# A change to a kernel

A Trainium2 kernel in raw Bass. Each change is traced through the code before it is run; then its result is given, and at the end why.

## The inputs

From the reference program:

~~~python
D_MODEL = 1024
BATCH = 1
SEQ = 256
DEPTH = 1
CHUNK = 64
MEM_LEN = 256
FOX_HEADS = 8
FOX_HEAD_DIM = 64
FOX_WIDTH = FOX_HEADS * FOX_HEAD_DIM
POOL_WIDTH = D_MODEL - FOX_WIDTH
POOL_WINDOWS = (2, 4, 8, 16)
POOL_GROUPS = len(POOL_WINDOWS)
POOL_GROUP_DIM = POOL_WIDTH // POOL_GROUPS
IN_COLS = 3 * FOX_WIDTH + POOL_WIDTH + FOX_HEADS
MEM_HEADS = 4
MEM_HEAD_DIM = 128
MEM_WIDTH = MEM_HEADS * MEM_HEAD_DIM
D_FF = ((-(-8 * D_MODEL // 3) + 255) // 256) * 256
Q_BLOCK = 128
EPS = 1e-6
DEPTH_2 = 2
N_A_LAYERS = DEPTH_2 // 2
N_B_LAYERS = DEPTH_2 - N_A_LAYERS
HEAD_DIM = 64
N_HEADS = D_MODEL // (2 * HEAD_DIM)
D_FF_2 = 2816
CONV_WIDTH = 3
NORM_EPS = 1e-6
_drawn_inputs = setup_inputs
def setup_inputs(seed=0):
    out = dict(first_inputs(seed))
    for name, value in second_inputs(seed + 1).items():
        if name != "x":
            out[name + "_2"] = value
    return out
def setup_inputs(seed=0):
    import zlib
    import numpy as np
    out = dict(_drawn_inputs(seed))
    spreads = {}
    factors = {'g_q_fox': 3.135,
     'g_k_fox': 3.151,
     'g_mem_q': 6.713,
     'g_mem_kv': 4.337,
     'g_q_mem': 6.553,
     'g_k_mem': 6.325,
     'g_ffn': 5.26,
     'kv_norm_g_2': 28.392,
     'attn_subln_g_2': 39.512,
     'norm_g_2': 6.601,
     'attn_lambda_2': 8.0}
    for name, (base, spread) in spreads.items():
        noise = np.random.default_rng([zlib.crc32(name.encode()), seed]).standard_normal(out[name].shape)
        drawn = base * np.exp(spread * noise) if base else spread * noise
        out[name] = __import__('jax').numpy.asarray(drawn.astype(out[name].dtype))
    for name, factor in factors.items():
        out[name] = (out[name] * factor).astype(out[name].dtype)
    return out
~~~

## The kernel

This version passes the check below. Parts that the changes do not touch are left out, as marked.

~~~python
import math
from contextlib import ExitStack
import numpy as np
import concourse.bass as bass
from concourse import mybir
F32 = mybir.dt.float32
F32R = mybir.dt.float32r
ALU = mybir.AluOpType
ACT = mybir.ActivationFunctionType
AX = mybir.AxisListType
P = 128
S = 256
TOKS = S // P
D = 1024
KD = D // P
HALF = 512
FOX_H, FOX_DH = 8, 64
MEM_H, MEM_DH = 4, 128
DIFF_H, DIFF_DH = 8, 64
FF = 2816
FJ = FF // 256
WINDOWS = (2, 4, 8, 16)
EPS = 1e-6
NEG = -1.0e37
RING = 3
UNIT = 2048
U_IN, U_MEMKV, U_OUT, U_MQ, U_MO = 0, 8, 12, 16, 18
U_FFN = (20, 53, 102, 135, 184)
# ... lines 29 to 37 stand in the diff
TD = {}
_x = _t = 0
for _n, _c in XT_ORDER:
    XT[_n], TD[_n] = _x, _t
    if _n == "cout":
        _x += _c
    else:
        _x += TOKS * _c
        _t += TOKS * _c // 2
CHUNKS = dict(XT_ORDER)
ST = {n: i for i, n in enumerate(["h0", "mem", "h1", "h2", "h3", "y0", "h4", "y1", "h5", "y2", "h6", "y3",
                                  "h7", "y4", "h8", "y5"])}
MEAN = {n: 4.0 if n in ("y0", "y2", "y3", "y5") else 1.0 for n in ST}
H_UP = {n: i for i, n in enumerate(["mq", "ffn0", "ffn1", "cin", "ffn2", "ffn3", "q", "ffn4", "out"])}
def h_ready(reader, t, half):
    return 4 * H_UP[reader] + 2 * t + half + 1
G_N2, G_CONV, G_ROWS1 = 0, 96, 120
G_MIX, G_MEMKV, G_MEMQ, G_FFN, G_KV, G_POOL, G_SUB, G_QF, G_KF, G_QM, G_KM = (
    120, 128, 136, 144, 152, 160, 164, 165, 166, 167, 168)
G_ROWS2 = 49
G_ONE = 169
def n2(layer, i):
    return G_N2 + (layer * 6 + i) * KD
def build(nc, a, out):
    lambda_init = 0.8 - 0.6 * math.exp(-0.3)
    SUB_M = 1.0 / (1.0 - lambda_init) ** 2
    slopes = [2.0 ** (-8.0 * (h + 1) / DIFF_H) for h in range(DIFF_H)]
    ctx = ExitStack()
    with ctx:
# ... lines 67 to 157 left out
        PAIR = [(B[0], B[1]), (B[2], B[3]), (B[4], B[5])]
# ... lines 159 to 167 left out
        w_hi, w_lo, w_used = sem("w_hi_written"), sem("w_lo_written"), sem("w_unit_used")
# ... lines 169 to 223 left out
        def _(sp):
            def load(u, slot, parts):
                if not (isinstance(u, int) and u < RING):
                    sp.wait_ge(w_lo, u - RING + 1)
                for dst, src in parts:
                    sp.dma_start(dst, src).then_inc(w_loaded[slot], 16)
# ... lines 230 to 233 left out
            def ffn(u0, w_gu, w_dn):
                gu = w_gu.rearrange("(k p) f -> p k f", p=P)
                def up(j, u, slot, k0):
                    r = raw[slot][:, :].rearrange("p (k c) -> p k c", k=4)
                    load(u, slot, [(r[:, :, 0:256], gu[:, k0:k0 + 4, bass.ds(j * 256, 256)]),
                                   (r[:, :, 256:512], gu[:, k0:k0 + 4, bass.ds(j * 256 + FF, 256)])])
                def down(j, u, slot):
                    rows = w_dn[bass.ds(j * 256, 256), :].rearrange("(k p) f -> p k f", p=P)
                    load(u, slot, [(raw[slot][:, D * k:D * k + D], rows[:, k, :]) for k in range(2)])
                up(0, u0, u0 % RING, 0)
                up(0, u0 + 1, (u0 + 1) % RING, 4)
                def step(i):
                    up(i + 1, u0 + 2 + 3 * i, (u0 + 2) % RING, 0)
                    up(i + 1, u0 + 3 + 3 * i, (u0 + 3) % RING, 4)
                    down(i, u0 + 4 + 3 * i, (u0 + 4) % RING)
                with sp.Fori(0, FJ - 2) as i:
                    step(i)
                step(FJ - 2)
                down(FJ - 1, u0 + 32, (u0 + 32) % RING)
            def k_groups(u0, w, cols):
                for g, col in enumerate(cols):
                    k_unit(u0 + 2 * g, w, 0, col)
                    k_unit(u0 + 2 * g + 1, w, 4, col)
# ... lines 257 to 263 left out
            ffn(U_FFN[0], a["w_gate_up"][0], a["w_down"][0])
            ffn(U_FFN[1], a["ffn_w_gu_2"][0, 0], a["ffn_w_down_2"][0, 0])
            k_groups(U_CIN, a["conv_w_in_2"][0], (0, 1024, 2048, 1536, 2560, 512))
            k_groups(U_COUT, a["conv_w_out_2"][0], (0, 512))
            ffn(U_FFN[2], a["ffn_w_gu_2"][0, 1], a["ffn_w_down_2"][0, 1])
            ffn(U_FFN[3], a["ffn_w_gu_2"][1, 0], a["ffn_w_down_2"][1, 0])
# ... lines 270 to 276 left out
            ffn(U_FFN[4], a["ffn_w_gu_2"][1, 1], a["ffn_w_down_2"][1, 1])
# ... lines 278 to 284 left out
        def _(pool):
# ... lines 286 to 384 left out
            pool.wait_ge(w_used, U_COUT + 4)
# ... lines 386 to 391 left out
            pool.wait_ge(w_used, U_FFN[3] + 32)
# ... lines 393 to 395 left out
            row_stat("y3")
            post_gain(4, 1, 3)
            row_stat("h7")
            pool.wait_ge(ht, 2 * HT_KD + 4)
            pool.wait_ge(rstd, 2 * ST["h7"] + 2)
            pool.memset(qz_g[1][DIFF_DH:P, 0], 0.0).then_inc(qz_ok, 1)
            pool.wait_ge(qz_ok, 5)
            pool.memset(qz_g[1][0:DIFF_DH, 1], 0.0).then_inc(qz_ok, 1)
            pool.wait_ge(qz_ok, 6)
            for p in range(4):
                c = slice(4 * p, 4 * p + 4)
                l0 = lsum[:, 8 * p:8 * p + 8].rearrange("p (h c t) -> p c t h", c=2, t=2)[:, 0]
                pool.wait_ge(at_e, D_E + 8 * (p + 1))
                e = epsl[:, c].rearrange("p (t h) -> p t h", t=2)
                link(pool.tensor_tensor(e, l0, l0, ALU.mult))
                pool.tensor_scalar(epsl[:, c], epsl[:, c], SUB_M * EPS, 0.0, ALU.mult, ALU.add).then_inc(eps_l, 1)
                pool.wait_ge(hn_sum, HN_D + p + 1)
                pool.tensor_tensor(HR[:, 4, c], HV[:, 4, c], mhalf[:, 0:4], ALU.pow).then_inc(hn_r, 1)
            row_stat("y4")
            post_gain(5, 1, 5)
            row_stat("h8")
            row_stat("y5")
        @block.scalar
        def _(act):
            act.dma_start(ident[:, :], a["c_ident"]).then_inc(in_id, 16)
            act.dma_start(grow2[0:8, :], a["g_mix"][0].rearrange("(k c) -> k c", c=P)).then_inc(in_xgain, 16)
            for t in range(TOKS):
                act.dma_start(h[:, t, :], a["x"][0, t * P:t * P + P, :]).then_inc(in_x[t], 16)
# ... lines 424 to 430 stand in the diff
            def split_at(*units):
                for u in units:
                    if u < UNITS:
                        split(u, u % RING, u // RING, home(u))
            def turned_hi(name, gain_cols, t, k0=0, k1=KD):
                for k in range(k0, min(k1, CHUNKS[name])):
                    if k % 2 == 0:
                        act.wait_ge(t_done, TD[name] + (t * CHUNKS[name] + k) // 2 + 1)
                    g = gain_cols(k)
                    act.activation(xhi[:, k, t * P:t * P + P], turn_banks(name)[k // 2][:, (k % 2) * P:(k % 2) * P + P], ACT.Copy,
                                   scale=gains[:, g:g + 1]).then_inc(xt_hi, 1)
            def tok_squares(stat, src, t, waits):
                for half in range(2):
                    if waits:
                        act.wait_ge(*waits[half])
                    if ST[stat] or half or t:
                        act.wait_ge(ssq, 4 * ST[stat] + 2 * t + half)
                    act.activation(junk[:, :], src(t, half), ACT.Square, scale=math.sqrt(MEAN[stat] / D),
                                   accum_out=SS[:, ST[stat], t, half:half + 1]).then_inc(ssq, 1)
            def h_squares(stat, reader, t):
                waits = [(in_x[t], 16)] * 2 if reader == "x" else [(h_up, h_ready(reader, t, half)) for half in range(2)]
                tok_squares(stat, lambda t, half: h[:, t, half * HALF:half * HALF + HALF], t, waits)
            def sum_squares(stat, reader, u_last, late_split=None, gain=0, pairs=PAIR, early=4):
                tok_squares(stat, lambda t, half: pairs[half][t][:, :], 0,
                            [(tok0_done, 2 * H_UP[reader] + half + 1) for half in range(2)])
                if late_split is not None:
                    split_at(*late_split)
                    turned_hi(reader, lambda k: gain + k, 0, 0, early)
                tok_squares(stat, lambda t, half: pairs[half][t][:, :], 1, [(w_used, u_last + 1)] * 2)
            def turned(name, gain_cols, u0, squares=lambda t: None, k0=0):
# ... lines 461 to 463 left out
                split_at(u0 + 2)
                squares(1)
            def evac(e, u_last, dst, pair, stat):
                act.wait_ge(w_used, u_last + 1)
# ... lines 468 to 475 left out
            def heads_out(n, dst, gain_col=None, scale=1.0, bank=T[0]):
                act.wait_ge(ht, 2 * n + 1)
                g = scale if gain_col is None else gains[:, gain_col:gain_col + 1]
# ... lines 479 to 501 left out
            def probs_out(r0, i, cols, bank=None):
# ... lines 503 to 505 left out
                src = T[i % 2] if bank is None else bank
# ... lines 507 to 555 left out
            for i in range(FOX_H):
# ... lines 557 to 562 left out
                elif i == 1:
# ... lines 564 to 566 left out
                elif i == 2:
# ... lines 568 to 572 left out
                elif i == 3:
                    mem_squares(1)
                    split_at(11)
                elif i == 4:
                    fill_evac(1, nat[:, 0, HALF:D], "mem")
                elif i == 5:
                    split_at(12)
                    head_square(2, nat[:, :, HALF:D], EV_MEMKV)
                elif i == 6:
                    split_at(13)
                    act.wait_ge(py_done, 1)
                    act.wait_ge(w_used, U_IN + 8)
# ... lines 585 to 602 left out
            for t in range(TOKS):
                act.wait_ge(*((w_used, U_MQ + 2) if t else (mq_tok0, 1)))
# ... lines 605 to 622 left out
            turned("mo", lambda k: G_ONE, U_MO)
            split_at(21)
            def kv_round_hi(r):
                t, k0 = r // 2, 4 * (r % 2)
                act.wait_ge(kv_t, r + 1)
                for j in range(4):
                    g = G_KV + k0 + j
                    ins = act.activation(yhi[:, k0 + j, t * P:t * P + P], T[1][:, j * P:j * P + P], ACT.Copy,
                                         scale=gains[:, g:g + 1])
                ins.then_inc(kv_hi, 1)
            def ffn(f, stat, reader, gain, k0=0, kv=False):
                u0 = U_FFN[f]
                v = u0 + 2
                turned(reader, lambda k: gain + k, u0, lambda t: h_squares(stat, reader, t), k0)
                def gate_of(j, u, pair):
                    act.wait_ge(w_used, u + 1)
                    if not (isinstance(j, int) and j == 0 and f == 0):
                        act.wait_ge(act_ok, 2 * (FJ * f + j))
                    for t in range(TOKS):
                        act.activation(gate[:, t, :], pair[t][:, 0:256], ACT.Silu,
                                       scale=RS[:, ST[stat], t:t + 1]).then_inc(gate_ok, 1)
                def act_out(j, hi=ahi[:, :]):
                    act.wait_ge(act_t, FJ * f + j + 1)
                    act.activation(hi, T[0][:, :], ACT.Copy).then_inc(act_hi, 1)
                split_at(u0 + 3)
                act.wait_ge(rstd, 2 * ST[stat] + 2)
                gate_of(0, u0 + 1, PAIR[0])
                def step(i, last=False, rounds=False):
                    split(v + 3 * i + 2, (v + 2) % RING, i + (v + 2) // RING)
                    act_out(i)
                    if rounds:
                        kv_round_hi(0)
                    split(v + 3 * i + 3, (v + 3) % RING, i + (v + 3) // RING)
                    gate_of(i + 1, v + 3 * i + 1, GU)
                    if rounds:
                        kv_round_hi(1)
                    if not (last and v + 3 * i + 4 >= UNITS):
                        split(v + 3 * i + 4, (v + 4) % RING, i + (v + 4) // RING)
                    if rounds:
                        kv_round_hi(2)
                if kv:
                    step(0, rounds=True)
                with act.Fori(1 if kv else 0, FJ - 2) as i:
                    step(i)
                step(FJ - 2, True)
                act_out(FJ - 1, last_hi)
                if kv:
                    kv_round_hi(3)
                split_at(u0 + 34)
            ffn(0, "h2", "ffn0", G_FFN)
            ffn(1, "h3", "ffn1", n2(0, 0))
            sum_squares("y0", "cin", U_FFN[1] + 32, (), n2(0, 2), early=8)
            turned("cin", lambda k: n2(0, 2) + k, U_CIN, lambda t: h_squares("h4", "cin", t), 8)
            def conv_evac(g):
                evac(EV_CIN + g, U_CIN + 2 * g + 1, conv_places[g][:, 0, :], PAIR[g % 3], "h4")
            def conv_u_out(p):
                act.wait_ge(conv_t, FEED_U[p])
                if p >= 2:
                    act.wait_ge(conv_c, p - 1)
                else:
                    act.wait_ge(pads_ok, 4)
                u = T[p % 2][:, :].rearrange("p (k t) -> p k t", k=2)
                act.activation(uT[:, 2 * p % 4:2 * p % 4 + 2, 2:2 + S], u, ACT.Copy)
                for k in (2 * p, 2 * p + 1):
                    ins = act.activation(convx[:, k, :], u[:, k % 2, :], ACT.Copy,
                                         scale=gains[:, G_CONV + 16 + k:G_CONV + 17 + k])
                ins.then_inc(conv_u, 1)
            def conv_hi(p):
                act.wait_ge(conv_x, p + 1)
                act.wait_ge(w_used, U_CIN + 11 if p < 2 else U_CIN + 12)
                act.activation(xhi[:, 2 * p:2 * p + 2, :], convx[:, 2 * p:2 * p + 2, :], ACT.Copy).then_inc(xt_hi, 2)
            split_at(U_CIN + 3)
            conv_evac(0)
            for g in (1, 2, 3):
                split_at(U_CIN + 2 * g + 2, U_CIN + 2 * g + 3)
# ... lines 698 to 700 left out
            split_at(U_CIN + 10)
            conv_u_out(1)
            split_at(U_CIN + 11)
# ... lines 704 to 713 left out
            sum_squares("y1", "ffn2", U_COUT + 3, (), n2(0, 4), early=8)
            ffn(2, "h5", "ffn2", n2(0, 4), k0=8)
            sum_squares("y2", "ffn3", U_FFN[2] + 32, (), n2(1, 0), early=8)
            ffn(3, "h6", "ffn3", n2(1, 0), 8, kv=True)
            sum_squares("y3", "q", U_FFN[3] + 32)
# ... lines 719 to 810 left out
            ffn(4, "h8", "ffn4", n2(1, 4), k0=8)
            sum_squares("y5", "out", U_FFN[4] + 32)
        @block.vector
        def _(dve):
# ... lines 815 to 819 left out
            def split(u, slot, to=None):
                dve.wait_ge(w_hi, u + 1)
                o = slot if to is None else to
                dve.tensor_tensor(wlo[o][:, :], raw[slot][:, :], whi[o][:, :].bitcast(F32), ALU.subtract)\
                    .then_inc(w_lo, 1)
            def split_at(*units):
                for u in units:
                    if u < UNITS:
                        split(u, u % RING, home(u))
# ... lines 829 to 837 left out
            def turned(name, gain_cols, u0, update=lambda t: None, late_split=None):
                update(0)
                if late_split == "before":
                    split_at(u0 + 1)
                turned_lo(name, gain_cols, 0, 0, 4)
                if late_split == "between":
                    split_at(u0 + 1)
# ... lines 845 to 847 left out
                split_at(u0 + 2)
            def evac(e, u_last, dst, pair, stat):
                dve.wait_ge(w_used, u_last + 1)
# ... lines 851 to 862 left out
            def heads_out(n, dst, gain_col=None, scale=1.0, bank=T[1]):
                dve.wait_ge(ht, 2 * n + 2)
                g = scale if gain_col is None else gains[:, gain_col:gain_col + 1]
                dve.tensor_scalar(dst, bank[:, :].rearrange("p (c t) -> p c t", c=2), g, None, ALU.mult)\
                    .then_inc(ht_d, 1)
            def h_update(reader, u_last, t, pairs=PAIR):
                for half in range(2):
                    dve.wait_ge(*((w_used, u_last + 1) if t else (tok0_done, 2 * H_UP[reader] + half + 1)))
                    part = h[:, t, half * HALF:half * HALF + HALF]
                    dve.tensor_tensor(part, part, pairs[half][t][:, :], ALU.add).then_inc(h_up, 1)
            def post_update(b, stat, reader, t, pairs=PAIR):
                if t == 0:
                    dve.wait_ge(post_in, 16 * (b + 1))
                else:
                    dve.wait_ge(h_up, h_ready(reader, 0, 1))
# ... lines 878 to 903 left out
            def fill_evac(unit, dst, stat):
                dve.wait_ge(w_used, unit + 1)
# ... lines 906 to 935 left out
            turned("x", lambda k: G_MIX + k, U_IN, late_split="between")
# ... lines 937 to 995 left out
            for i in range(FOX_H):
                if i == 0:
                    mem_round_lo(1)
                elif i == 1:
# ... lines 1000 to 1004 left out
                elif i == 1:
                    fill_evac(U_IN + 7, Z[:, 1, 1024:1536], "h0")
                    split_at(9)
                elif i == 2:
                    split_at(10)
                elif i == 3:
# ... lines 1011 to 1016 left out
                elif i == 4:
# ... lines 1018 to 1022 left out
                elif i == 5:
                    split_at(12)
                    head_sum(2, MEM_H, MEM_DH)
                elif i == 6:
# ... lines 1027 to 1078 left out
            turned("mo", lambda k: G_ONE, U_MO)
            def kv_round_lo(r):
                t, k0 = r // 2, 4 * (r % 2)
                dve.wait_ge(kv_hi, r + 1)
                for j in range(4):
                    g, x = G_KV + k0 + j, slice(t * P, t * P + P)
                    ins = dve.scalar_tensor_tensor(out=ylo[:, k0 + j, x], in0=T[1][:, j * P:j * P + P],
                                                   scalar=gains[:, g:g + 1], in1=yhi[:, k0 + j, x].bitcast(F32),
                                                   op0=ALU.mult, op1=ALU.subtract)
                ins.then_inc(kv_lo, 1)
            def ffn(f, stat, reader, gain, update=lambda t: None, late_split=None, kv=False):
                u0 = U_FFN[f]
                v = u0 + 2
                turned(reader, lambda k: gain + k, u0, update, late_split)
                def act_of(j, pair):
                    for t in range(TOKS):
                        dve.wait_ge(gate_ok, 2 * (FJ * f + j) + t + 1)
                        dve.scalar_tensor_tensor(out=actn[:, t, :], in0=pair[t][:, 256:512],
                                                 scalar=RS[:, ST[stat], t:t + 1], in1=gate[:, t, :],
                                                 op0=ALU.mult, op1=ALU.mult).then_inc(act_ok, 1)
                def act_out(j, hi=ahi[:, :], lo=alo[:, :]):
                    dve.wait_ge(act_hi, FJ * f + j + 1)
                    dve.tensor_tensor(lo, T[0][:, :], hi.bitcast(F32), ALU.subtract).then_inc(act_lo, 1)
                split_at(u0 + 3)
                dve.wait_ge(rstd, 2 * ST[stat] + 2)
                act_of(0, PAIR[0])
                def step(i, last=False, rounds=False):
                    split(v + 3 * i + 2, (v + 2) % RING)
                    act_out(i)
                    if rounds:
                        kv_round_lo(0)
                    split(v + 3 * i + 3, (v + 3) % RING)
                    act_of(i + 1, GU)
                    if rounds:
                        kv_round_lo(1)
                    if not (last and v + 3 * i + 4 >= UNITS):
                        split(v + 3 * i + 4, (v + 4) % RING)
                    if rounds:
                        kv_round_lo(2)
                if kv:
                    step(0, rounds=True)
                with dve.Fori(1 if kv else 0, FJ - 2) as i:
                    step(i)
                step(FJ - 2, True)
                act_out(FJ - 1, last_hi, last_lo)
                if kv:
                    kv_round_lo(3)
                split_at(u0 + 34)
            ffn(0, "h2", "ffn0", G_FFN, lambda t: h_update("ffn0", U_MO + 1, t),
                late_split="between")
            ffn(1, "h3", "ffn1", n2(0, 0), lambda t: h_update("ffn1", U_FFN[0] + 32, t))
            turned("cin", lambda k: n2(0, 2) + k, U_CIN, lambda t: post_update(0, "y0", "cin", t))
            def conv_evac(g):
                evac(EV_CIN + g, U_CIN + 2 * g + 1, conv_places[g][:, 1, :], PAIR[g % 3], "h4")
            def conv_taps(p):
                dve.wait_ge(conv_u, p + 1)
                for w in (1, 0):
                    for k in (2 * p, 2 * p + 1):
                        if w == 0 and k == 2 * p:
                            dve.wait_ge(dve_step, steps[0])
                        g = gains[:, G_CONV + 8 * w + k:G_CONV + 8 * w + k + 1]
                        ins = dve.scalar_tensor_tensor(out=convx[:, k, :], in0=uT[:, k % 4, w:w + S], scalar=g,
                                                       in1=convx[:, k, :], op0=ALU.mult, op1=ALU.add)
                    if w:
                        steps[0] += 1
                        ins.then_inc(dve_step, 1)
                ins.then_inc(conv_c, 1)
# ... lines 1146 to 1155 left out
            split_at(U_CIN + 3)
            conv_evac(0)
            for g in (1, 2, 3):
                split_at(U_CIN + 2 * g + 2, U_CIN + 2 * g + 3)
# ... lines 1160 to 1164 left out
            split_at(U_CIN + 10)
            conv_taps(1)
            conv_gate(0)
            split_at(U_CIN + 11)
# ... lines 1169 to 1181 left out
            ffn(2, "h5", "ffn2", n2(0, 4), lambda t: post_update(1, "y1", "ffn2", t))
            ffn(3, "h6", "ffn3", n2(1, 0), lambda t: post_update(2, "y2", "ffn3", t), kv=True)
# ... lines 1184 to 1300 left out
            ffn(4, "h8", "ffn4", n2(1, 4), lambda t: post_update(4, "y4", "ffn4", t, AO))
# ... lines 1302 to 1304 left out
        def _(pe):
            def turn(name, t, j, src, waits):
                for w in waits(t, j // 2):
                    pe.wait_ge(*w)
                if t:
                    pe.wait_ge(xt_lo, XT[name] + 2 * j + 2)
                for k in (2 * j, 2 * j + 1):
                    ins = pe.transpose(turn_banks(name)[j][:, (k % 2) * P:(k % 2) * P + P], src[:, t, k * P:k * P + P], ident[:, :])
                ins.then_inc(t_done, 1)
            def product(bank, s, c, k, t, first, last, hi=xhi, lo=xlo):
# ... lines 1315 to 1317 left out
                return pe.matmul(bank[:, :], hi[:, k, x], whi[s][:, c], start=False, stop=last)
            def columns(k):
                return slice(k % 4 * HALF, k % 4 * HALF + HALF)
            def k_unit(u, banks, k0, hi=xhi, lo=xlo):
# ... lines 1322 to 1325 left out
                ins.then_inc(w_used, 1)
# ... lines 1327 to 1329 left out
            def first_group(u, name, banks, src, waits, halves=False, tok0=None, turned=False, turn_at=(5, 7)):
                for j in range(0 if turned else 2 if halves else 4):
                    turn(name, 0, j, src, waits)
                for t in range(TOKS):
                    for k in range(KD):
                        if t == 0 and k % 4 == 0:
                            pe.wait_ge(w_lo, u + k // 4 + 1)
                        pe.wait_ge(xt_lo, XT[name] + t * KD + k + 1)
                        ins = product(banks[t], home(u + k // 4), columns(k), k, t, k == 0, k == KD - 1)
                        if t and k % 4 == 3:
                            ins.then_inc(w_used, 1)
                        if tok0 and t == 0 and k == KD - 1:
                            ins.then_inc(tok0, 1)
                        if halves and t == 0 and k == 3:
                            turn(name, 0, 2, src, waits)
                            turn(name, 0, 3, src, waits)
                        if t == 0 and k in turn_at:
                            turn(name, 1, 2 * turn_at.index(k), src, waits)
                            turn(name, 1, 2 * turn_at.index(k) + 1, src, waits)
            def last_group(u, banks):
                for t in range(TOKS):
                    for k in range(KD):
# ... lines 1352 to 1354 left out
                        if t and k % 4 == 3:
                            ins.then_inc(w_used, 1)
                        if t == 0 and k in (0, KD - 1):
                            ins.then_inc(tok0_done, 1)
            def h_waits(reader):
                return lambda t, half: [(h_up, h_ready(reader, t, half))]
# ... lines 1361 to 1382 left out
            def fill(n0, n1):
                for n in range(n0, n1):
# ... lines 1385 to 1391 left out
                    elif m == 0:
                        pe.wait_ge(ev_a, EV_P + g)
                    elif m == 4 and g:
# ... lines 1395 to 1399 left out
                    if m % 8 == 7:
                        ins.then_inc(w_used, 1)
                    elif m == 11:
                        ins.then_inc(fill_tok0, 1)
            def causal_turn(i, src, done, bank=None):
                for b in range(3):
                    ins = pe.transpose((T[i % 2] if bank is None else bank)[:, b * P:b * P + P], src[:, b * P:b * P + P],
# ... lines 1407 to 1435 left out
            first_group(U_IN, "x", PAIR[0], h, lambda t, half: [(in_x[t], 16)])
# ... lines 1437 to 1459 left out
            ins.then_inc(w_used, 1)
# ... lines 1461 to 1532 left out
            out_part(U_OUT, OUTP[0], 1, 4).then_inc(w_used, 1)
# ... lines 1534 to 1542 left out
            out_part(U_OUT + 1, OUTP[1], 1, 4).then_inc(w_used, 1)
# ... lines 1544 to 1549 left out
            out_part(U_OUT + 2, OUTP[0], 1, 0).then_inc(w_used, 1)
            t_free_heads(HT_KM)
            for j in range(4):
                turn("mq", 0, j, h, h_waits("mq"))
            out_part(U_OUT + 3, OUTP[1], 1, 0).then_inc(w_used, 1)
            first_group(U_MQ, "mq", PAIR[0], h, h_waits("mq"), tok0=mq_tok0, turned=True, turn_at=(3, 5))
# ... lines 1556 to 1582 left out
            for i in range(MEM_H):
                pe.wait_ge(at_e, M_E + 2 * i + 2)
                if i >= 2:
                    pe.wait_ge(at_c, M_R + i - 1)
                for t in range(TOKS):
                    for b in range(2):
                        c = (2 * t + b) * P
                        ins = pe.transpose(T[i % 2][:, c:c + P], mprobs[i][:, c:c + P], ident[:, :])
                ins.then_inc(at_r, 1)
                if i:
                    mem_values(i - 1)
            mem_values(MEM_H - 1)
            for j in range(2):
                turn("mo", 0, j, nat, lambda t, half: [(at_o, 3)])
            for j in range(2):
                turn("mo", 1, j, nat, lambda t, half: [(at_o, 4)])
            for t in range(TOKS):
                for half in range(2):
                    for k in range(4):
                        if t == 0:
                            pe.wait_ge(w_lo, U_MO + half + 1)
                        pe.wait_ge(xt_lo, XT["mo"] + 4 * t + k + 1)
                        ins = product(PAIR[half][t], (U_MO + half) % RING, columns(k), k, t, k == 0, k == 3)
                    ins.then_inc(w_used if t else tok0_done, 1)
            def kv_round(r):
                t, k0 = r // 2, 4 * (r % 2)
                if r:
                    pe.wait_ge(kv_lo, r)
                for j in range(4):
                    ins = pe.transpose(T[1][:, j * P:j * P + P], h[:, t, (k0 + j) * P:(k0 + j) * P + P], ident[:, :])
                ins.then_inc(kv_t, 1)
            def ffn(f, reader, waits, kv=False):
                u0 = U_FFN[f]
                first_group(u0, reader, PAIR[0], h, waits)
                def up_unit(u, slot, k0):
                    pe.wait_ge(w_lo, u + 1)
                    for k in range(k0, k0 + 4):
                        for t in range(TOKS):
                            ins = product(GU[t], slot, columns(k), k, t, k == 0, k == KD - 1)
                    ins.then_inc(w_used, 1)
                def down(slot, t, half, first=False, last=False):
                    hi, lo = (last_hi, last_lo) if last else (ahi, alo)
                    for k in range(2):
                        c = slice(k * D + half * HALF, k * D + half * HALF + HALF)
                        x = slice((2 * k + t) * P, (2 * k + t) * P + P)
                        o = PAIR[half][t][:, :]
                        pe.matmul(o, lo[:, x], whi[slot][:, c], start=first and k == 0, stop=False)
                        pe.matmul(o, hi[:, x], wlo[slot][:, c], start=False, stop=False)
                        ins = pe.matmul(o, hi[:, x], whi[slot][:, c], start=False, stop=last and k == 1)
                    return ins
                def down_ready(u, j):
                    pe.wait_ge(w_lo, u + 1)
                    pe.wait_ge(act_lo, FJ * f + j + 1)
                def turn_act(j):
                    pe.wait_ge(act_ok, 2 * (FJ * f + j) + 2)
                    for k in range(2):
                        for t in range(TOKS):
                            ins = pe.transpose(T[0][:, (2 * k + t) * P:(2 * k + t) * P + P],
                                               actn[:, t, k * P:k * P + P], ident[:, :])
                    ins.then_inc(act_t, 1)
                v = u0 + 2
                def up(i, first):
                    if not first:
                        pe.wait_ge(act_ok, 2 * (FJ * f + i) + 2)
                    up_unit(v + 3 * i, v % RING, 0)
                    turn_act(i)
                    up_unit(v + 3 * i + 1, (v + 1) % RING, 4)
                def down_step(i, first):
                    down_ready(v + 3 * i + 2, i)
                    for t in range(TOKS):
                        for half in range(2):
                            ins = down((v + 2) % RING, t, half, first)
                    ins.then_inc(w_used, 1)
                if kv:
                    up_unit(v, v % RING, 0)
                    turn_act(0)
                    kv_round(0)
                    up_unit(v + 1, (v + 1) % RING, 4)
                    kv_round(1)
                    down_step(0, True)
                    kv_round(2)
                else:
                    up(0, True)
                    down_step(0, True)
                with pe.Fori(1, FJ - 2) as i:
                    up(i, False)
                    down_step(i, False)
                up(FJ - 2, False)
                if kv:
                    kv_round(3)
                u, last = u0 + 31, u0 + 32
                down_ready(u, FJ - 2)
                down(u % RING, 0, 0)
                down(u % RING, 0, 1)
                turn_act(FJ - 1)
                down(u % RING, 1, 0)
                down(u % RING, 1, 1).then_inc(w_used, 1)
                down_ready(last, FJ - 1)
                down(last % RING, 0, 0, last=True).then_inc(tok0_done, 1)
                down(last % RING, 0, 1, last=True).then_inc(tok0_done, 1)
                down(last % RING, 1, 0, last=True)
                down(last % RING, 1, 1, last=True).then_inc(w_used, 1)
            ffn(0, "ffn0", h_waits("ffn0"))
            ffn(1, "ffn1", h_waits("ffn1"))
            first_group(U_CIN, "cin", PAIR[0], h, h_waits("cin"))
            def conv_feed(p, is_b):
                if not is_b:
                    pe.wait_ge(conv_p, p // 2 + 1)
                    src = Z[:, :, 512:1024] if p < 2 else Z[:, :, 1536:2048]
                    if p >= 2:
                        pe.wait_ge(conv_x, p - 1)
                else:
                    evacuated(EV_CIN + (0 if p < 2 else 5))
                    src = Z[:, :, 0:512] if p < 2 else nat[:, :, 512:1024]
                    pe.wait_ge(conv_u, p + 1)
                for k in range(2):
                    c = (2 * p + k) % 4 * P
                    for t in range(TOKS):
                        ins = pe.transpose(T[p % 2][:, (2 * k + t) * P:(2 * k + t) * P + P], src[:, t, c:c + P],
                                           ident[:, :])
                ins.then_inc(conv_t, 1)
            group(U_CIN + 2, PAIR[1])
            group(U_CIN + 4, PAIR[2])
            evacuated(EV_CIN)
            k_unit(U_CIN + 6, PAIR[0], 0)
            conv_feed(0, False)
            k_unit(U_CIN + 7, PAIR[0], 4)
            conv_feed(1, False)
            conv_feed(0, True)
            evacuated(EV_CIN + 1)
            k_unit(U_CIN + 8, PAIR[1], 0)
            conv_feed(1, True)
            k_unit(U_CIN + 9, PAIR[1], 4)
            evacuated(EV_CIN + 2)
            k_unit(U_CIN + 10, PAIR[2], 0)
            conv_feed(2, False)
            conv_feed(3, False)
            k_unit(U_CIN + 11, PAIR[2], 4)
            evacuated(EV_CIN + 3)
            for k in range(KD):
                if k % 4 == 0:
                    pe.wait_ge(w_lo, U_COUT + k // 4 + 1)
                if k % 2 == 0:
                    pe.wait_ge(xt_lo, XT["cout"] + k + 2)
                for t in range(TOKS):
                    ins = product(PAIR[0][t], (U_COUT + k // 4) % RING, columns(k), k, t, k == 0, k == KD - 1)
                if k % 4 == 3:
                    ins.then_inc(w_used, 1)
                if k < 2:
                    conv_feed(k + 2, True)
            last_group(U_COUT + 2, PAIR[1])
            ffn(2, "ffn2", h_waits("ffn2"))
            ffn(3, "ffn3", h_waits("ffn3"), kv=True)
            def q_round(j):
                if j >= 2:
                    pe.wait_ge(q_lo, j - 1)
                for k in (2 * j, 2 * j + 1):
                    for t in range(TOKS):
                        ins = pe.transpose(T[j % 2][:, (2 * (k % 2) + t) * P:(2 * (k % 2) + t) * P + P],
                                           h[:, t, k * P:k * P + P], ident[:, :])
                ins.then_inc(q_t, 1)
            def triples(u, banks, n0, n1, hi, lo):
                for n in range(n0, n1):
                    m = n % 8
                    k, t = n // 8 * 4 + m // 2, m % 2
                    if m == 0:
                        pe.wait_ge(w_lo, u + n // 8 + 1)
                    ins = product(banks[t], (u + n // 8) % RING, columns(k), k, t, k == 0, k == KD - 1, hi, lo)
                    if m == 7:
                        ins.then_inc(w_used, 1)
            def out_heads(half, k, t):
                u = U_O + half + (0 if k < 4 else 2)
                ins = product(AO[half][t], u % RING, columns(k), k, t, k == 0, k == KD - 1)
                if k == KD - 1 or k == 3 and t:
                    ins.then_inc(w_used if t else tok0_done, 1)
            def heads_pair(p):
                pe.wait_ge(at_o, 4 + p + 1)
                if p:
                    pe.wait_ge(ao_lo, p)
                for c in range(2):
                    for t in range(TOKS):
                        ins = pe.transpose(T[1][:, (2 * c + t) * P:(2 * c + t) * P + P],
                                           nat[:, t, (2 * p + c) * P:(2 * p + c) * P + P], ident[:, :])
# ... lines 1766 to 1812 left out
            def fill(i, part):
# ... lines 1814 to 1818 left out
                elif i < 6:
# ... lines 1820 to 1833 left out
                elif i == 6:
# ... lines 1835 to 1839 left out
                elif i == 7:
# ... lines 1841 to 1851 left out
            for i in range(DIFF_H):
# ... lines 1853 to 1856 left out
                elif i == 3:
# ... lines 1858 to 1900 left out
            ffn(4, "ffn4", h_waits("ffn4"))
# ... lines 1902 to 1937 left out
~~~

## The check

Each version is built for the chip and then run in the instruction-level simulator with its race detector on. The run must end, and the outputs must be finite and agree with the reference within bounds. A version can fail by a data race, a semaphore race, a deadlock, NaN or inf, wrong values, a read of memory that it has not written, or a refusal by the build. The simulator fills memory that was never written with NaN and refuses most reads of bytes that still belong to an earlier tile.

## Change 1, to the kernel above

~~~diff
--- before.py
+++ after.py
@@ -29,9 +29,9 @@
 U_CIN, U_COUT = 86, 98
 U_K, U_Q0, U_V0, U_Q1, U_V1, U_O = 168, 172, 174, 176, 178, 180
 UNITS = 217
-APART = (U_CIN + 1,) + tuple(u + 1 for u in U_FFN)
+APART = (U_CIN,) + U_FFN
 def home(u):
-    return RING if u in APART else u % RING
+    return RING if u in APART else (u - 1 if u - 1 in APART else u) % RING
 XT_ORDER = [("x", 8), ("mq", 8), ("mo", 4), ("ffn0", 8), ("ffn1", 8), ("cin", 8),
             ("cout", 8), ("ffn2", 8), ("ffn3", 8), ("ffn4", 8)]
 XT = {}
@@ -424,7 +424,11 @@
             def split(u, slot, n, to=None):
                 act.wait_ge(w_loaded[slot], 32 * (n + 1))
                 if to == RING:
+                    act.wait_ge(w_used, u - RING - 2)
+                elif to is not None and to != slot:
                     act.wait_ge(w_used, u - RING)
+                elif to is not None and u - RING in APART:
+                    act.wait_ge(w_used, u - RING + 2)
                 elif not (isinstance(u, int) and u < RING):
                     act.wait_ge(w_used, u - RING + 1)
                 act.activation(whi[slot if to is None else to][:, :], raw[slot][:, :], ACT.Copy).then_inc(w_hi, 1)
~~~

### Trace

1. The hunks in order.
 - `APART` now lists `U_CIN` and the `U_FFN` values (86; 20, 53, 102, 135, 184) instead of each plus one. `home(u)` sends those units to split slot 3 and their successors u0+1 to slot u0 % 3. This places units in `whi` and `wlo`.
 - ACT's `split` gets new thresholds on `w_used`: u-5 for slot 3, u-3 for a displaced unit, and u-1 when u-3 is in `APART`. `raw` slots and `w_loaded` counts are unchanged.

2. Do the new thresholds protect the earlier occupants? Take u0=53.
 - Slot 3 last held unit 20. The threshold 48 covers it.
 - Unit 54 goes to slot 53%3=2, whose earlier ring occupant is 50. The wait is `w_used` >= 51, which suffices.
 - Unit 55 goes to slot 1 and waits for 53, covering unit 52.
 - Unit 56 goes to slot 2, occupied by 54. It waits for 55, meaning unit 54 is used.
 - Unit 57 is split in the loop into slot 0. It waits for 55, and slot 0 last held 51.
 As arithmetic on `home`, every threshold holds.

3. Could the later wait for u0+3 deadlock? `split_at(u0 + 3)` on ACT now needs both first-group units used. PE's `first_group` waits only on `w_lo` for u0 and u0+1 and on `xt_lo`. The following `gate_of(0, u0 + 1, ...)` needs the same count u0+2. No cycle appears here.

4. Does every writer of an `APART` unit go through `home`?
 - For unit 20, `turned("mo", ..., U_MO)` ends in `split_at(u0 + 2)`, which is unit 20. `split_at(21)` follows. Both pass `home(u)` on ACT and DVE, so slots 3 and 2 are written, and PE's `home(u + k // 4)` reads those.
 - For unit 53, ffn 0 has v=22 and FJ=11. The tail `step(FJ - 2, True)` runs with i=9, so its three splits are units 51, 52 and `v + 3 * i + 4` = 53.
 - That last call is `split(v + 3 * i + 4, (v + 4) % RING, i + (v + 4) // RING)` with no `to`. ACT therefore writes `whi[2]`.
 - DVE's `split(v + 3 * i + 4, (v + 4) % RING)` likewise writes `wlo[2]`.
 - Only `split_at(u0 + 34)`, unit 54, uses `home`.

5. What does PE then read for unit 53? `first_group(53, ...)` indexes `home(53)` = 3, which still holds unit 20's halves. Waiting `w_lo` >= 54 succeeds, so the product uses `w_gate_up` columns of the previous FFN. The values would be finite and wrong. The same mismatch recurs at units 86 and 135, which are the u0+33 of ffn 1 and ffn 2.

6. Do units 53 and 54 also collide, both now landing in slot 2? ACT writes `whi[2]` for 53, runs `act_out(FJ - 1, last_hi)`, then writes `whi[2]` for 54. DVE's split of 53 reads `whi[2]` in `raw[slot] - whi[o]` after `w_hi` >= 54. The question is whether ACT's second write follows that read.
 - ACT's waits for 54 are `w_loaded[0]` and `w_used` >= 51.
 - The load of 54 on SP waits `w_lo` >= 52, which unit 51's split satisfies.
 - `act_out` waits `act_t` >= 11. PE's `turn_act(10)` supplies it after `act_ok` 22 and after `down_ready(51, 9)`, i.e. `w_lo` >= 52.
 - DVE issues `act_of(10)` before `split(53)`, so `act_ok` 22 says nothing about that split.
 - `down_ready(last, ...)` is later on PE and ACT does not wait on it here.
 None of these implies `w_lo` >= 54.

7. Is there a real overlap window? DVE starts the split of 53 after `act_of(10)`: 2048 fp32 elements, roughly 2.3 µs at the 1x rate the Trainium skill's Vector engine page gives for a two-tensor operation. Meanwhile PE turns four blocks and ACT copies 512 columns, after which ACT may overwrite `whi[2]`. ACT and DVE are separate instruction streams joined only by semaphores, as the Trainium skill's architecture page says. The write and read are unordered.

8. Remaining place: ffn 3's tail unit is 168, not in `APART`, and ffn 4's is 217, skipped by `UNITS`. Neither adds a fault.

9. Weighing: stale slot 3 makes the values wrong on every schedule, but that shows only when outputs are compared. The unordered write and read of `whi[2]` come earlier, at the tail of ffn 0, and the race detector should meet them during the run. The forecast is a data race first, with wrong values behind it.

Verdict before the run: it fails with a data race (chance of passing: 3 in 100).

### Result

The version failed with a data race.

~~~text
RaceCondition: Single-core race (core 0)
WRITE(w_hi2) without proper synchronization with prior op READ(w_hi2) which is DVE instruction #271, but this WRITE is only synchronized with DVE instructions through #270.
Prior Instruction I-2573 : DVE TensorTensor wait:S[w_hi_written]>=54 out=[dt.float32r@w_lo2_set:[[2048, 128], [1, 2048]]] in=[dt.float32@w_raw2_set:[[2048, 128], [1, 2048]], dt.float32@w_hi2_set:[[2048, 128], [1, 2048]]] op=AluOpType.subtract  update:S[w_lo_written]++1
Current Instruction I-1292 : ACT Activation wait:S[w_unit_used]>=51 out=[dt.float32r@w_hi2_set:[[2048, 128], [1, 2048]]] in=[dt.float32@w_raw0_set:[[2048, 128], [1, 2048]], 0, 1, 0] func=ActivationFunctionType.Copy  update:S[w_hi_written]++1
~~~

## Trying a fix

Steps 4 and 6 found this. I-1292 is ACT's split of unit 54, with `w_unit_used` >= 51. I-2573 is DVE's split of unit 53, with `w_hi_written` >= 54. Both use `w_hi2_set` because `step(FJ - 2, True)` sends unit 53 to its ring slot. Both tail calls need `home`, which cures units 86 and 135 too.

~~~diff
--- before.py
+++ after.py
@@ -662,5 +662,5 @@
                         kv_round_hi(1)
                     if not (last and v + 3 * i + 4 >= UNITS):
-                        split(v + 3 * i + 4, (v + 4) % RING, i + (v + 4) // RING)
+                        split(v + 3 * i + 4, (v + 4) % RING, i + (v + 4) // RING, home(v + 3 * i + 4) if last else None)
                     if rounds:
                         kv_round_hi(2)
@@ -1117,5 +1117,5 @@
                         kv_round_lo(1)
                     if not (last and v + 3 * i + 4 >= UNITS):
-                        split(v + 3 * i + 4, (v + 4) % RING)
+                        split(v + 3 * i + 4, (v + 4) % RING, home(v + 3 * i + 4) if last else None)
                     if rounds:
                         kv_round_lo(2)
~~~

Unit 53 goes to slot 3 on ACT and DVE, where PE reads it, and unit 54 alone takes slot 2 after unit 50 is used. Unit 168 keeps slot 0 and its old threshold; semaphore counts do not move. The remaining risk is a left-out split or another use of slot 3's memory near unit 102 or 184, now written at an earlier count. The printed lines show neither, so a pass is likely. Chance of passing: 88 in 100.

The patched version passed the check.

The pass fits the cause: units 53 and 54 no longer share `whi[2]`, and unit 53 is where PE reads it. The patched version was not run on a chip. The patch cures the fault and keeps the whole change, with no added wait. The forecast took it that no left-out split and no left-out use of slot 3's memory would clash. Those lines are not printed, and the run met no clash. Defaulting `to` to `home(u)` for integer `u` inside both `split` helpers would be another place, not run.

## Why change 1 failed

The deciding rule, from the code and the message: a slot's rewrite must be ordered after every read of what it replaces, and a `w_used` count chosen from the slot map is sure to reach only the last unit that the map puts there, here unit 50 and not unit 53. Before the change `home(54)` was 3 and unit 53 belonged in slot 2, so the two splits never met.

By the code, a chip would be harmed through the same misplacement: PE's `first_group` reads slot 3, still unit 20 (not run). The raced `wlo[2]` result itself is overwritten by unit 54's before any PE read.

The trace in hindsight. One sentence of step 3 is false: `first_group` does not wait only on `w_lo` and `xt_lo`, since its `turn` calls also wait on `h_up` through `h_waits`. DVE raises those `h_up` counts in `turned`, before its own `split_at(u0 + 3)`; the call for the second token tile is in left-out lines. Step 3's finding of no cycle stands, and the patched version ran to its end with the same wait. Steps 4 and 6 decided it, and both hold.

Step 6's claim that `act_ok` 22 says nothing about the later subtraction is borne out by the message, in which ACT is synchronized only through the DVE instruction before it.

Step 5's second fault, PE reading unit 20's halves from slot 3, was masked by the race and did not show in a run. The patched version lacks it: its tail `split` calls on ACT and DVE write units 53, 86 and 135 where `home` sends the reader.

To carry over. When a change remaps which slot a unit lives in, check every writer that computes its slot directly instead of through the map. Then check each slot's rewrite against the reader of whatever that direct writer put there.
